# A change to a kernel

A Trainium2 kernel in Tile. Each change is traced through the code before it is run; then its result is given, and at the end why.

## The inputs

From the reference program:

~~~python
D_MODEL = 1024
BATCH = 1
SEQ = 512
DEPTH = 1
DEC_BATCH = 8
DEC_SEQ = 4
PAST_LEN = 256
PAGE_SIZE = 128
D_CONV = 512
CONV_WIDTH = 3
N_HEADS = 8
HEAD_DIM = 64
D_ATTN = N_HEADS * HEAD_DIM
Q_BLOCK = 128
N_GROUPS = 4
EXPERTS_PER_GROUP = 4
N_EXPERTS = N_GROUPS * EXPERTS_PER_GROUP
TOP_K = 2
D_EXPERT = 512
LN_EPS = 1e-5
DEEPNORM_ALPHA = (2 * DEPTH) ** 0.25
DEEPNORM_BETA = (8 * DEPTH) ** -0.25
N_IN = 3 * D_CONV + 3 * D_ATTN + N_HEADS + 2 * D_MODEL
SPLIT_POINTS = (D_CONV, 2 * D_CONV, 3 * D_CONV,
                3 * D_CONV + D_ATTN, 3 * D_CONV + 2 * D_ATTN, 3 * D_CONV + 3 * D_ATTN,
                3 * D_CONV + 3 * D_ATTN + N_HEADS, 3 * D_CONV + 3 * D_ATTN + N_HEADS + D_MODEL)
kernel_name = 'hybrid_conv_fox_hmoe_decode_step'
_drawn_inputs = setup_inputs
def setup_inputs(seed: int = 0) -> dict:
    key = jax.random.key(seed)
    ks = jax.random.split(key, 24)
    n_pages = PAST_LEN // PAGE_SIZE
    n_used = DEC_BATCH * n_pages
    n_pool = n_used + (n_used + 3) // 4
    f32 = jnp.float32
    nrm = lambda k, shape, s: jax.random.normal(k, shape, f32) * s
    page_table = jax.random.permutation(ks[0], n_pool)[:n_used].reshape(DEC_BATCH, n_pages).astype(jnp.int32)
    return {
        'x_prompt': nrm(ks[1], (BATCH, SEQ, D_MODEL), 1.0),
        'x_sample': nrm(ks[2], (DEC_BATCH, DEC_SEQ, D_MODEL), 1.0),
        'cache_k': nrm(ks[3], (DEPTH, n_pool, PAGE_SIZE, N_HEADS, HEAD_DIM), 1.0),
        'cache_v': nrm(ks[4], (DEPTH, n_pool, PAGE_SIZE, N_HEADS, HEAD_DIM), 1.0),
        'cache_logf': jax.nn.log_sigmoid(3.0 + nrm(ks[5], (DEPTH, n_pool, PAGE_SIZE, N_HEADS), 1.0)),
        'state_conv': nrm(ks[6], (DEPTH, DEC_BATCH, CONV_WIDTH - 1, D_CONV), 0.5),
        'page_table': page_table,
        'w_in': nrm(ks[7], (DEPTH, D_MODEL, N_IN), D_MODEL ** -0.5),
        'b_f': 3.0 + nrm(ks[8], (DEPTH, N_HEADS), 0.5),
        'conv_w': nrm(ks[9], (DEPTH, CONV_WIDTH, D_CONV), 0.5),
        'w_conv_out': nrm(ks[10], (DEPTH, D_CONV, D_MODEL), D_CONV ** -0.5),
        'w_attn_out': nrm(ks[11], (DEPTH, D_ATTN, D_MODEL), D_ATTN ** -0.5),
        'w_o': nrm(ks[12], (DEPTH, D_MODEL, D_MODEL), DEEPNORM_BETA * D_MODEL ** -0.5),
        'ln1_g': 1.0 + nrm(ks[13], (DEPTH, D_MODEL), 0.05),
        'ln1_b': nrm(ks[14], (DEPTH, D_MODEL), 0.02),
        'w_group': nrm(ks[15], (DEPTH, D_MODEL, N_GROUPS), D_MODEL ** -0.5),
        'w_router': nrm(ks[16], (DEPTH, D_MODEL, N_EXPERTS), D_MODEL ** -0.5),
        'w1': nrm(ks[17], (DEPTH, N_EXPERTS, D_MODEL, D_EXPERT), D_MODEL ** -0.5),
        'w3': nrm(ks[18], (DEPTH, N_EXPERTS, D_MODEL, D_EXPERT), D_MODEL ** -0.5),
        'w2': nrm(ks[19], (DEPTH, N_EXPERTS, D_EXPERT, D_MODEL), DEEPNORM_BETA * D_EXPERT ** -0.5),
        'ln2_g': 1.0 + nrm(ks[20], (DEPTH, D_MODEL), 0.05),
        'ln2_b': nrm(ks[21], (DEPTH, D_MODEL), 0.02),
    }
def setup_inputs(seed=0):
    import zlib
    import numpy as np
    out = dict(_drawn_inputs(seed))
    spreads = {}
    factors = {'cache_logf': 4.753, 'ln2_b': 2.755}
    for name, (base, spread) in spreads.items():
        noise = np.random.default_rng([zlib.crc32(name.encode()), seed]).standard_normal(out[name].shape)
        drawn = base * np.exp(spread * noise) if base else spread * noise
        out[name] = __import__('jax').numpy.asarray(drawn.astype(out[name].dtype))
    for name, factor in factors.items():
        out[name] = (out[name] * factor).astype(out[name].dtype)
    return out
~~~

## The kernel

This version passes the check below. Parts that the changes do not touch are left out, as marked.

~~~python
from contextlib import ExitStack
import concourse.bass as bass
import concourse.tile as tile
from concourse import mybir
from concourse._compat import with_exitstack
from concourse.masks import make_identity
import concourse._compat as _compat
def _quiet(msg, *args, **kwargs):
    kwargs.pop("level", None)
_compat.warn_once_per_call_stack = _quiet
_compat.log.warn_once_per_call_stack = _quiet
F32 = mybir.dt.float32
F32R = mybir.dt.float32r
BF = mybir.dt.bfloat16
F16 = mybir.dt.float16
I32 = mybir.dt.int32
AF = mybir.ActivationFunctionType
ALU = mybir.AluOpType
AX = mybir.AxisListType.X
PSUM = bass.MemoryType.PSUM
D = 1024
NPR = 512
NSM = 32
T = NPR + NSM
HT = T // 2
NT = 5
NH = 8
HD = 64
PG = 128
NE = 16
NG = 4
EG = 4
NR = NG + NE
DE = 512
EPS = 1e-5
ALPHA = 2.0 ** 0.25
CAP = 96
BIG = 1.0e30
FAR = 1024.0
NRB = 2
NPRE = 6
UN0 = 2
SB = 3
NE0 = 2
TAIL = """add20 add01 mean0- add11 mean1- add21 mean2- square0- gain0- square1- factor0- offset0- square2- out0s copy30
gain1- factor1- copy31 mean3- square3- offset1- out1a gain2- factor2- copy40 offset2- copy41 out2s mean4- square4- gain3-
factor3- offset3- out3s gain4- factor4- offset_half40 offset_half41"""
WB = 4
KC = 2
ORDER = (4, 0, 1, 2, 3)
RING = ["pre"] * NPRE + ["rawb"] * NRB + ["raw"] * 2 + ["whl"] * 4 + ["half"] * 6
LAG = 2
MID = 4
FIRST = (1, 2, 3, 0, 4)
WARM = 8
DIRECT = (0, 2)
LNP = (1, 3)
ZJOB = 2
WK = (6, 4, 7, 5, 3, 16, 3)
XF = 3
VCUT = (0, 2, 5, 8)
RV = (0,)
QK0 = 5
QK1 = 4
XW = 3
CW = 3
X1Q = "gggaa"
ZPE = (3, 4)
AHEAD = 5
THR0 = 20
YB = 2
NXG = 3
VW = 260
HELD = (13, 14)
GATED = (17, 18, 19, 20, 21)
C_XC, C_BG, C_CG, C_Q, C_K, C_V, C_FG, C_GA, C_GB = 0, 512, 1024, 1536, 2048, 2560, 3072, 3080, 4104
@with_exitstack
def layer_kernel(ctx: ExitStack, tc: tile.TileContext, i_, o_):
    nc = tc.nc
    mm = nc.tensor.matmul
# ... lines 81 to 108 left out
    def rows_of(t):
        return 128 if t < 4 else NSM
    x1d = tc.dram_tile([T, D], F32, name="x1d")
    acc = tc.dram_tile([T, D], F32, name="acc")
    cdr = tc.dram_tile([NH, NPR], F32, name="cdr")
    const = ctx.enter_context(tc.tile_pool(name="const", bufs=1))
    base_p = ctx.enter_context(tc.tile_pool(name="basep", bufs=1))
    psum = ctx.enter_context(tc.tile_pool(name="psum", bufs=1, space=PSUM))
    ph1 = ExitStack()
    p1 = ph1.enter_context(tc.tile_pool(name="p1", bufs=1))
    pha = ExitStack()
    pa = pha.enter_context(tc.tile_pool(name="pa", bufs=1, side="right"))
    def half(name, shape, dt=F32):
        return base_p.tile(shape, dt, name=name, tag="half", bufs=6)
    def halves_of(name, shape, dt=F32):
        return [half(f"{name}{a}", shape, dt) for a in range(2)]
    def ps_mm(name):
        return psum.tile([128, 2, 512], F32, name=name, tag="mm", bufs=2)
    def ps_s(name):
        return psum.tile([128, 512], F32, name=name, tag="s", bufs=2)
    def ps_t(name):
        return psum.tile([128, 4, 128], F32, name=name, tag="t", bufs=1)
    def ps_o(name):
        return psum.tile([128, 4, 128], F32, name=name, tag="o", bufs=1)
    def ps_4(name):
        return ps_s(name).rearrange("p (a b) -> p a b", a=4)
    def split(src, shape, name, eng=None, rnd=None):
        both = base_p.tile([128, 2] + shape[1:], F32R, name=name + "s", tag="whl", bufs=WB)
        h, l = both[:, 0], both[:, 1]
        if rnd:
            rnd.tensor_copy(h, src)
        else:
            nc.scalar.activation(h, src, AF.Copy)
        (eng or nc.vector).tensor_sub(l, src, h.bitcast(F32))
        return h, l
    def mm3(out, ah, al, bh, bl, first, last):
        mm(out, al, bh, start=first, stop=False)
        mm(out, ah, bl, start=False, stop=False)
        return mm(out, ah, bh, start=False, stop=last)
    onesb = const.tile([128, 128], BF, name="onesb")
    nc.vector.memset(onesb, 1.0)
    def keep_warm(out, n):
        for a in range(n):
            mm(out, onesb, onesb.unsqueeze(1).to_broadcast([128, 4, 128]), start=True, stop=True)
    keep_warm(ps_s("wake"), WARM)
    ident = const.tile([128, 128], F32, name="ident")
    make_identity(nc, ident)
    def f8(name, dt=F32, shape=None):
        return p1.tile(shape or [128, 4, T], dt, name=name, tag="f8", bufs=5)
    def raw_tile(name, w=256):
        return base_p.tile([128, 8, w], F32, name=name, tag="raw", bufs=2)
    def raw_in(c0, name, w=256):
        r = raw_tile(name, w)
        raw_ins.append(nc.sync.dma_start(r, w_in[:, :, c0:c0 + w]))
        return r
    raw_ins = []
    xa = [f8(f"xa{a}", shape=[128, 2, D]) for a in range(3)]
    def x_in(t):
        n = rows_of(t)
        nc.sync.dma_start(xa[t // 2][:n, t % 2], x_p[t * 128:(t + 1) * 128, :] if t < 4 else x_s)
# ... lines 169 to 177 left out
    bfb = pa.tile([128, NH], F32, name="bfb")
    nc.gpsimd.dma_start(bfb, i_["b_f"].to_broadcast([128, NH]))
    cw = p1.tile([128, 3, 4], F32, name="cw")
    nc.gpsimd.dma_start(cw, i_["conv_w"].rearrange("l j (f p) -> p (l j) f", p=128),
                        allow_slow_non_contiguous=True)
    st_sb = p1.tile([16, 512], F32, name="st_sb", tag="stsb")
    nc.gpsimd.dma_start(st_sb, st_rows)
    ptb = pa.tile([128, 16], I32, name="ptb")
    nc.gpsimd.dma_start(ptb, ptab.rearrange("n j -> (n j)").unsqueeze(0).to_broadcast([128, 16]))
    pt16 = pa.tile([16, 1], I32, name="pt16")
    for j in range(2):
        nc.gpsimd.dma_start(pt16[8 * j:8 * j + 8, :], ptab[:, j:j + 1])
    wrr = const.tile([128, 8, NR], F32, name="wrr")
    nc.gpsimd.dma_start(wrr[:, :, :NG], w_g)
    nc.gpsimd.dma_start(wrr[:, :, NG:], w_r)
    gb = const.tile([128, 2, 8], F32, name="gb")
# ... lines 194 to 211 left out
    smp = pa.tile([128, 8, NSM], F32, name="smp")
    sel = const.tile([128, NSM], F32, name="sel")
    halves = [(0, slice(0, HT)), (1, slice(HT, T))]
    def sample_rows(name, smp, w_of, n, part):
        pm = ps_mm(name)
        for i in range(2):
            for c in range(4):
                k = 2 * c + i
                mm(pm[32 * c:32 * c + 32, 0, :n], smp[:, k], w_of(k), start=i == 0, stop=i == 1,
                   skip_group_check=True)
        nc.scalar.activation(part[:, :n], pm[:, 0, :n], AF.Copy)
        mm(pm[:NSM, 1, :n], sel, part[:, :n], start=True, stop=True)
        return pm[:NSM, 1, :n]
    v = pa.tile([128, NT, 512], F32, name="v")
    zf = pa.tile([128, NT, NH], F32, name="zf")
# ... lines 227 to 229 left out
    for un in range(2):
# ... lines 231 to 239 left out
        def w_of(k):
            i = max(i for i in range(3) if cuts[i] <= k)
            return hl[i][0][:, k - cuts[i]], hl[i][1][:, k - cuts[i]]
        for t in (range(NT) if un == 0 else (4, 0, 1, 2, 3)):
# ... lines 244 to 259 left out
            else:
                part = pa.tile([128, VW], F32, name="vpart", tag="at_t", bufs=2)
# ... lines 262 to 270 left out
    lft = pa.tile([128, NT, NH], F32, name="lft")
    def fs(name):
        return pa.tile([128, NT * NH], F32, name=name)
    az, ez, u, lu = fs("az"), fs("ez"), fs("uz"), fs("lu")
    nc.scalar.activation(az, zz, AF.Abs)
    nc.scalar.activation(ez, az, AF.Exp, scale=-1.0)
    nc.vector.tensor_scalar(u, ez, 1.0, None, op0=ALU.add)
    ln_done = nc.scalar.activation(lu, u, AF.Ln)
    wtab = const.tile([128, 1], F32, name="wtab")
    with tc.issue_after(ln_done.ins):
        nc.scalar.activation(wtab, az[:, 0:1], AF.Exp, scale=0.0)
    nc.vector.tensor_scalar(lu, lu, 1e-30, None, op0=ALU.add)
    nc.vector.tensor_scalar(u, u, 1.0, 1e-30, op0=ALU.subtract, op1=ALU.add)
# ... lines 284 to 291 left out
    identb = const.tile([128, 128], BF, name="identb")
    nc.vector.tensor_copy(identb, ident)
    ones = pa.tile([128, 288], F32, name="ones")
    nc.gpsimd.memset(ones, 1.0)
    upto = pa.tile([128, 128], F32, name="upto")
    nc.gpsimd.affine_select(upto, ones[:, :128], pattern=[[1, 128]], compare_op=ALU.is_ge, fill=0.0,
                            base=0, channel_multiplier=-1)
    upto4 = pa.tile([NSM, NSM], F32, name="upto4")
    nc.gpsimd.affine_select(upto4.rearrange("p (n q) -> p n q", q=4),
                            upto[:NSM, :NSM].rearrange("p (n q) -> p n q", q=4), pattern=[[-4, 8], [0, 4]],
                            compare_op=ALU.is_ge, fill=0.0, base=0, channel_multiplier=1)
    cmask = pa.tile([128, 128], BF, name="cmask")
    nc.gpsimd.memset(cmask, 0.0)
    nc.gpsimd.affine_select(cmask, cmask, pattern=[[-1, 128]], compare_op=ALU.is_ge, fill=-BIG,
                            base=0, channel_multiplier=1)
    later = pa.tile([128, 128], F32, name="later")
    nc.gpsimd.affine_select(later, ones[:, :128], pattern=[[-1, 128]], compare_op=ALU.is_gt, fill=0.0,
                            base=0, channel_multiplier=1)
    before = const.tile([128, 128], BF, name="before")
    nc.gpsimd.affine_select(before, ones[:, :128], pattern=[[1, 128]], compare_op=ALU.is_gt, fill=0.0,
                            base=0, channel_multiplier=-1)
    rsel = pa.tile([NH, 4, NH, 4], F32, name="rsel")
    nc.gpsimd.affine_select(rsel, ones[:NH, :128].rearrange("p (a b c) -> p a b c", a=4, b=NH),
                            pattern=[[0, 4], [1, NH], [0, 4]], compare_op=ALU.is_equal, fill=0.0,
                            base=0, channel_multiplier=-1)
    prow = const.tile([128, 1], I32, name="prow")
    nc.gpsimd.iota(prow, pattern=[[0, 1]], base=0, channel_multiplier=1)
    pcol = const.tile([128, 1], F32, name="pcol")
    nc.vector.tensor_copy(pcol, prow)
    slot = const.tile([128, CAP], BF, name="slot")
    nc.gpsimd.iota(slot, pattern=[[1, CAP]], base=1, channel_multiplier=0,
                   allow_small_or_imprecise_dtypes=True)
    rn = pa.tile([128, 2], F32, name="rn")
    rni = pa.tile([128, 2], I32, name="rni")
# ... lines 326 to 328 left out
    coln = p1.tile([128, 2, 8, 4], F32, name="coln", tag="trc", bufs=2)
    nc.gpsimd.iota(coln[:, 0], pattern=[[1, 8], [0, 4]], base=0, channel_multiplier=0,
                   allow_small_or_imprecise_dtypes=True)
    nc.gpsimd.iota(coln[:, 1], pattern=[[0, 8], [1, 4]], base=0, channel_multiplier=0,
                   allow_small_or_imprecise_dtypes=True)
    smask = pa.tile([128, 2, 32], BF, name="smask")
    for g in range(2):
        a = p1.tile([128, 32], F32, name="sma", tag="tra", bufs=2)
        b = p1.tile([128, 32], F32, name="smb", tag="trb", bufs=2)
# ... lines 338 to 343 left out
    pgi = pa.tile([128, 16], I32, name="pgi")
# ... lines 345 to 347 left out
    def page(rows, x, slot_):
        nc.gpsimd.indirect_dma_start(out=pages[slot_ // 4][:, slot_ % 4], out_offset=None, in_=rows,
                                     in_offset=bass.IndirectOffsetOnAxis(ap=pgi[:, x:x + 1], axis=0))
    for x in range(8):
        page(ck_rows, x, x)
    def proj_steps(wh, wl, box, name="pj"):
        pm = ps_mm(name)
        for hf, cs in halves:
            for k in range(8):
                mm3(pm[:, hf, :HT], wh[:, k], wl[:, k], xth[k // 4][:, k % 4, cs], xtl[k // 4][:, k % 4, cs], k == 0, k == 7)
                if k == 3:
                    yield
            if hf == 0:
                yield
        box.append(pm[:, :, :HT])
    def proj(wh, wl):
        box = []
        for _ in proj_steps(wh, wl, box):
            pass
        return box[0]
    def h2(ap):
        return ap.rearrange("p (a b) -> p a b", a=2)
    def cols(raw, c, name):
        return split(raw[:, :, c * 128:(c + 1) * 128], [128, 8, 128], name)
    qT, kT = f8("qT"), f8("kT")
    def qk_steps(un):
        raws = [raw_in(c0 + 256 * un, "wqk") for c0 in (C_Q, C_K)]
        for c in range(2):
            for dst, raw, sc in ((qT, raws[0], HD ** -0.5), (kT, raws[1], 1.0)):
                box = []
                yield from proj_steps(*cols(raw, c, "wqk"), box)
                nc.scalar.activation(h2(dst[:, 2 * un + c]), box[0], AF.Copy, scale=sc)
                yield
    stT = p1.tile([128, 4, 16], F32, name="stT")
    ych, ycl = f8("ych", F32R), f8("ycl", F32R)
    ctl = p1.tile([128, 4, 2 + 16], F32, name="ctl")
    def conv_steps():
        for un in range(2):
# ... lines 386 to 389 left out
            for c in range(2):
# ... lines 391 to 393 left out
                cg = p1.tile([128, T], F32, name="cg", tag="tra", bufs=2)
# ... lines 395 to 399 left out
                U = p1.tile([128, 2 + NPR + 48], F32, name="U", tag="trb", bufs=2)
# ... lines 401 to 407 left out
                V = p1.tile([128, T], F32, name="V", tag="trc", bufs=2)
# ... lines 409 to 421 left out
            for c in range(2):
# ... lines 423 to 425 left out
                V = vs[c]
# ... lines 427 to 430 left out
    def run(gen, n=10 ** 9):
        for _ in range(n):
            if next(gen, run) is run:
                return
# ... lines 435 to 443 left out
    cq = pa.tile([128, 4, NH], F32, name="cq")
    nc.vector.tensor_copy(cq.rearrange("p t h -> p (t h)"), cpv[:, :32])
    esb = pa.tile([NH, NSM], F32, name="esb")
# ... lines 447 to 450 left out
    nege = pa.tile([NH, NSM], F32, name="nege")
# ... lines 452 to 460 left out
    cc = p1.tile([NH, NPR], F32, name="cc", tag="stsb")
# ... lines 462 to 464 left out
    def later_steps():
        yield from qk_steps(1)
        yield from conv_steps()
    rest = later_steps()
    OT = f8("OT")
    ckbs = {}
    qks = {}
    def scores(pr, i):
        if i == 0:
            ckbs[pr] = pa.tile([128, 2, NPR], F32, name="ckb", tag="ckb", bufs=2)
            for hh in range(2):
                nc.gpsimd.dma_start(ckbs[pr][:, hh], cdr[2 * pr + hh:2 * pr + hh + 1, :].to_broadcast([128, NPR]))
        if i == 1:
            both = base_p.tile([128, 2, 2, NPR], F32R, name="qks", tag="whl", bufs=WB)
# ... lines 479 to 484 left out
        nm = pa.tile([128, 3, 2], F32, name="nm", tag="nm", bufs=4)
# ... lines 486 to 499 left out
        for hh in range(2):
            S = Ss[hh]
            h = 2 * pr + hh
            tt = pa.tile([128, 512], F32, name="at_t", tag="at_t", bufs=2)
# ... lines 504 to 506 left out
            pp = pa.tile([128, 512], F32, name="at_p", tag="at_p", bufs=4)
# ... lines 508 to 514 left out
    def weights_t(i, pp):
        ptp = ps_mm("ptp")
        for hh in range(2):
            for j in range(i + 1):
                nc.tensor.transpose(ptp[:, hh, j * 128:(j + 1) * 128], pp[hh][:, j * 128:(j + 1) * 128], ident)
        pt = pa.tile([128, 2, 512], F32, name="at_pt", tag="at_pt", bufs=2)
        n = 128 * (i + 1)
        nc.scalar.activation(pt[:, :, :n], ptp[:, :, :n], AF.Copy)
        return pt
    def values(pr, i, pt):
        po = (ps_t if i % 2 else ps_o)("po")[:, 0]
        for j in range(i + 1):
            for hh in range(2):
                h = 2 * pr + hh
                mm(po[64 * hh:64 * hh + 64], v[:, j, h * HD:(h + 1) * HD], pt[:, hh, j * 128:(j + 1) * 128],
                   start=j == 0, stop=j == i, skip_group_check=True)
        nc.scalar.activation(OT[:, pr, i * 128:(i + 1) * 128], po, AF.Copy)
    jobs = [(pr, i) for pr in range(4) for i in range(4)]
    pp = scores(*jobs[0])
    for x, (pr, i) in enumerate(jobs):
        if x == 13:
            lg = pa.tile([16, PG, NH], F32, name="lg", tag="ckb", bufs=2)
            nc.gpsimd.indirect_dma_start(out=lg.rearrange("p a b -> p (a b)"), out_offset=None, in_=cf_rows,
                                         in_offset=bass.IndirectOffsetOnAxis(ap=pt16[:, 0:1], axis=0))
        if x == ZJOB:
            zero = p1.tile([128, 512], F32, name="zero", tag="stsb")
# ... lines 541 to 556 left out
    lt = pa.tile([128, 16, NH], F32, name="lt", tag="lt")
# ... lines 558 to 564 left out
    dd = pa.tile([128, 2, 64], F32, name="dd", tag="dd")
    nc.vector.tensor_copy(dd, dps[:, 0].rearrange("p (a b) -> p a b", a=2))
    for g in range(2):
        tg = NPR + 16 * g
        qbd = pa.tile([128, 4, 4, 32], F32, name="qbd", tag="at_t", bufs=2)
# ... lines 570 to 576 left out
        eqr = pa.tile([NH, 4, NH, 4], F32, name="eqr", tag="eqr")
# ... lines 578 to 581 left out
        dde = pa.tile([128, 2, 32, 4], F32, name="dde", tag="dde")
# ... lines 583 to 585 left out
        S = ps_s("Ss")
# ... lines 587 to 594 left out
        for j in range(2):
            kts = []
            for n in range(4):
# ... lines 598 to 602 left out
                if n % 2 == 0:
                    kts.append(pa.tile([128, 2, 4, 128], F32, name="kt", tag="at_pt", bufs=2))
# ... lines 605 to 611 left out
        nm = pa.tile([128, 3], F32, name="nms", tag="nm", bufs=4)
        nc.vector.tensor_reduce(nm[:, 0:1], S[:, :288], axis=AX, op=ALU.max, negate=True)
        pp = pa.tile([128, 288], F32, name="sp", tag="at_t", bufs=2)
# ... lines 615 to 623 left out
        pt = pa.tile([128, 3, 128], F32, name="spt", tag="at_pt", bufs=2)
# ... lines 625 to 636 left out
        so = pa.tile([128, 512], F32, name="so", tag="at_p", bufs=4)
# ... lines 638 to 650 left out
    for t in range(NT):
# ... lines 652 to 655 left out
        ko = pa.tile([128, 4, 128], F32, name="ko", tag="at_p", bufs=4)
# ... lines 657 to 664 left out
    cpo = p1.tile([2, 512], F32, name="cpo", tag="tra", bufs=2)
# ... lines 666 to 670 left out
    cso = p1.tile([16, 512], F32, name="cso", tag="tra", bufs=2)
    nc.vector.tensor_copy(cso, cps[:16].rearrange("p a b -> p (a b)"))
    nc.gpsimd.dma_start(cs_o, cso)
    def raw_4k(src, name, tag="raw"):
        r = base_p.tile([128, 4, 512], F32, name=name, tag=tag, bufs=2)
        nc.sync.dma_start(r, src)
        return r
    pha.close()
    pr_p = ctx.enter_context(tc.tile_pool(name="prp", bufs=1, side="right"))
# ... lines 680 to 682 left out
    def piece_of(e, j):
        if j < 4:
            return [2, 2, 512], [(w[:, e, j], i) for i, w in enumerate((w1, w3))]
        return [2, D], [(w2[:, e, 2 * (j - 4):2 * (j - 4) + 2], None)]
    def raw_e(e, j):
        if ring["e"]:
            assert ring["e"][0][0] == (e, j)
            return ring["e"].pop(0)[1]
        return raw_load(e, j)
    def raw_load(e, j):
# ... lines 693 to 699 left out
        elif kind == "pre":
            r = pr_p.tile(shape, F32, name=name, tag="pre", bufs=NPRE)
        elif kind == "raw":
            r = base_p.tile(shape, F32, name=name, tag="raw", bufs=2)
        elif kind == "whl":
            r = base_p.tile(shape, F32, name=name, tag="whl", bufs=WB)
        else:
            r = p2.tile(shape, F32, name=name, tag="rawb", bufs=NRB)
# ... lines 708 to 715 left out
        if behind is not None:
            for ld in lds:
                tc.add_manual_dep(ld.ins, behind.ins.name,
# ... lines 719 to 723 left out
    def branch(w_out, c_gate, sh, sl, first):
        late = []
        def output(f, e, wh, wl, c):
            m = mix[f // 4][:, f % 4]
            py = ps_mm("py")
            for hf, cs in halves:
                for k in range(4):
                    mm3(py[:, hf, :HT], wh[:, k, c * 128:(c + 1) * 128], wl[:, k, c * 128:(c + 1) * 128],
                        sh[:, k, cs], sl[:, k, cs], k == 0, k == 3)
            if first:
                nc.vector.tensor_mul(h2(m), h2(e), py[:, :, :HT])
            else:
                nc.vector.tensor_mul(h2(e), h2(e), py[:, :, :HT])
                nc.vector.tensor_add(m, m, e)
        for un in range(4):
# ... lines 739 to 745 left out
            for c in range(2):
# ... lines 747 to 749 left out
                e = p1.tile([128, T], F32, name="sg", tag=("tra", "trb", "trc")[f % 3], bufs=2)
# ... lines 751 to 773 left out
    p2 = ctx.enter_context(tc.tile_pool(name="p2", bufs=1))
    msm = p2.tile([128, 8, NSM], F32, name="msm", tag="soh", bufs=2)
# ... lines 776 to 778 left out
    xgs = []
    for b in range(NXG):
        xgs.append(p2.tile([128, D], F32, name=f"xg{b}"))
# ... lines 782 to 787 left out
    def lnw(i, w):
        for a, nm_ in enumerate((f"ln{i}_g", f"ln{i}_b")):
            nc.sync.dma_start(w[a], i_[nm_].to_broadcast([128, D]))
        return w
    wr3 = p2.tile([128, 2, 8, 32], F32, name="wr3", tag="xgh", bufs=1)
# ... lines 793 to 797 left out
    def small(name, shape, dt=F32):
        return p2.tile([128] + shape, dt, name=name)
    def bc(ap, k):
        return ap.unsqueeze(len(ap.shape)).to_broadcast(list(ap.shape) + [k])
    order = ORDER
    tokc = small("tokc", [NT, 2], BF)
    tokh = small("tokh", [NT], F16)
# ... lines 805 to 810 left out
    nc.gpsimd.affine_select(thr, thr, pattern=[[-1, 4], [1, 4]], compare_op=ALU.is_ge, fill=-2.0e-38,
                            base=0, channel_multiplier=0)
    cb = small("cb", [2, 32])
    stt = p2.tile([128, NT, 2, 6], F32, name="stt")
    mvs = p2.tile([128, NT, 5], F32, name="mvs")
    def ln_stats(z, n, t, a):
        nc.vector.bn_stats(stt[:n, t, a], z[:n, a * 512:(a + 1) * 512])
    def ln_scale(n, t):
        m = mvs[:n, t]
        nc.vector.bn_aggr(m[:, 0:2], stt[:n, t])
        i = nc.vector.tensor_scalar(m[:, 2:3], m[:, 1:2], EPS, None, op0=ALU.add)
        nc.scalar.activation(m[:, 2:3], m[:, 2:3], AF.Sqrt)
        nc.vector.reciprocal(m[:, 3:4], m[:, 2:3])
        return m, i
    warm = p2.tile([128, 1], F32, name="warm")
    nc.vector.memset(warm, 1.0)
    def warm_sqrt():
        nc.scalar.activation(warm, warm, AF.Sqrt)
# ... lines 829 to 833 left out
    lpart = p2.tile([128, NT, 128], F32, name="lpart", tag="xgl", bufs=1)
# ... lines 835 to 840 left out
    def parts_of(x, n, cm=None):
# ... lines 842 to 849 left out
        zT = p2.tile([128, 4, 128], F32, name="zT", tag=("hh", "hl")[x % 2], bufs=1)
# ... lines 851 to 867 left out
        dv = p2.tile([128, 5, 4, 4], F32, name="dv", tag="dv", bufs=2)
# ... lines 869 to 881 left out
    def ln1_out(x):
# ... lines 883 to 885 left out
        x1 = p2.tile([128, D], F32, name="x1", tag="y", bufs=YB) if x < NT - 1 else rsm
# ... lines 887 to 891 left out
            def pre(a, prev):
                cs = slice(512 * a, 512 * a + 512)
                with tc.issue_after(prev.ins):
                    return nc.vector.scalar_tensor_tensor(x1[:m, cs], res[t][:m, cs], sc[:, 0:1], ln_g[:m, cs],
                                                          op0=ALU.subtract, op1=ALU.mult)
            def post(a, prev):
                cs = slice(512 * a, 512 * a + 512)
                with tc.issue_after(prev.ins):
                    return nc.vector.scalar_tensor_tensor(x1[:m, cs], x1[:m, cs], sc[:, 3:4], ln_b[:m, cs],
                                                          op0=ALU.mult, op1=ALU.add)
# ... lines 902 to 915 left out
    for n in range(2):
# ... lines 917 to 922 left out
        for x in (FIRST if n == 0 else range(NT)):
            t = order[x]
            if (n, x) == (0, 3):
                ones2 = p2.tile([128, 128], F32, name="ones2", tag="soh", bufs=2)
                nc.gpsimd.memset(ones2, 1.0)
                wsum = p2.tile([128, 2, 32], F32, name="wsum", tag="dv", bufs=2)
# ... lines 929 to 942 left out
            else:
                part = p2.tile([128, 512], F32, name="opart", tag="su", bufs=1)
                po = sample_rows("pos", msm, lambda k: raw_o[2 * n + k // 4][:, k % 4], 512, part)
            nc.vector.scalar_tensor_tensor(res[t][:m, cs], res[t][:m, cs], ALPHA, po, op0=ALU.mult, op1=ALU.add)
            ln_stats(res[t], m, t, n)
            if n == 1:
                sc, agg_last = ln_scale(m, t)
                cm = p2.tile([128, NR], F32, name="cm", tag="cm", bufs=2)
# ... lines 951 to 957 left out
                def both(x=x, cm=cm):
                    parts_of(x, 1, cm)
                    if x < NT - 1:
                        ln1_out(x)
# ... lines 962 to 967 left out
    keep_warm(wk[0], WK[3])
    pos = small("pos", [NT, NE], BF)
    nc.vector.scalar_tensor_tensor(pos.rearrange(flat), pps[:, :NT * NE], 1.0, asf.rearrange(flat),
                                   op0=ALU.add, op1=ALU.mult)
    E0 = NE - KC
    yhl, ohT = {}, {}
    gat = small("gat", [NE])
    gat2 = small("gat2", [NE, 2])
    gix = small("gix", [NE], I32)
    onehot = {}
    def onehots(e):
        oh = p2.tile([128, NT, CAP], BF, name="soh", tag="soh", bufs=2)
        nc.vector.tensor_tensor(oh, slot.unsqueeze(1).to_broadcast([128, NT, CAP]), bc(pos[:, :, e], CAP),
                                op=ALU.is_equal)
        onehot[e] = oh
        return oh
    def gate_of(e, parts):
        nc.vector.tensor_reduce(gat[:CAP, e:e + 1], parts, axis=AX, op=ALU.add)
        if e < E0:
            nc.scalar.activation(gat2[64:, e, 0:1], gat[:64, e:e + 1], AF.Copy)
            for q in range(4):
                nc.scalar.activation(gat2[32 * q:32 * q + 32, e, 1:2], gat[64:96, e:e + 1], AF.Copy)
    def to_index(e, me):
        return nc.vector.tensor_scalar(gix[:CAP, e:e + 1], me, FAR, None, op0=ALU.add)
    def place(e):
        pmt = ps_s("pmt")
        oh = onehots(e)
        for x in range(NT):
            mm(pmt[:CAP, :5], oh[:, x], mv[:, x, e], start=x == 0, stop=x == NT - 1)
        me = p2.tile([CAP, 1], F32, name="me", tag="me", bufs=2)
        nc.vector.tensor_reduce(me, pmt[:CAP, 0:2], axis=AX, op=ALU.add)
        to_index(e, me)
        gate_of(e, pmt[:CAP, 2:5])
    def gather(e):
        return nc.gpsimd.indirect_dma_start(out=xgs[e % NXG][:CAP], out_offset=None, in_=x1d,
                                     in_offset=bass.IndirectOffsetOnAxis(ap=gix[:CAP, e:e + 1], axis=0),
                                     bounds_check=T - 1, oob_is_err=False)
    def place_early(e):
        oh = onehots(e)
        pm0 = ps_s("pm0")
        for x in range(NT):
            mm(pm0[:CAP, :1], oh[:, x], tokh[:, x:x + 1], start=x == 0, stop=x == NT - 1)
        return to_index(e, pm0[:CAP, :1]), gather(e)
    def gates_early(e):
        oh = onehot[e]
        pg0 = ps_s("pg0")
        for x in range(NT):
            mm(pg0[:CAP, :3], oh[:, x], mv[:, x, e, 2:5], start=x == 0, stop=x == NT - 1)
        gate_of(e, pg0[:CAP, :3])
    gix0, first = place_early(0)
    second = place_early(1)[1]
# ... lines 1019 to 1021 left out
    oh1 = small("oh1", [NT, NE])
    oh2 = small("oh2", [NT, NE])
    nc.vector.scalar_tensor_tensor(oh1, rank[:, :, NG:], 0.0, asf, op0=ALU.is_equal, op1=ALU.mult)
    nc.vector.tensor_sub(oh2, asf, oh1)
    pick = p2.tile([128, NT, NE], F32, name="pick", tag="dv", bufs=2)
    m1, m2, gm = small("m1", [NT]), small("m2", [NT]), small("gm", [NT])
    nc.vector.tensor_mul(pick, oh1, el)
    nc.vector.tensor_reduce(m1, pick, axis=AX, op=ALU.add)
    nc.vector.tensor_mul(pick, oh2, el)
    nc.vector.tensor_reduce(m2, pick, axis=AX, op=ALU.add)
    ge = small("ge", [NT, 4])
    nc.vector.tensor_mul(ge, goh, gl)
    nc.vector.tensor_reduce(gm, ge, axis=AX, op=ALU.add)
    nc.vector.tensor_sub(ge, gl, bc(gm, 4))
    nc.scalar.activation(ge, ge, AF.Exp)
    pg = small("pg", [NT])
    nc.vector.tensor_reduce(pg, ge, axis=AX, op=ALU.add)
    nc.vector.reciprocal(pg, pg)
    nc.vector.tensor_scalar(pg, pg, 1.0 / ALPHA, None, op0=ALU.mult)
    w2e = small("w2e", [NT])
    nc.vector.tensor_sub(w2e, m2, m1)
    nc.scalar.activation(w2e, w2e, AF.Exp)
    nc.scalar.activation(wtab, w2e[:, 0:1], AF.Silu, scale=0.0)
    wa = small("wa", [NT])
    nc.vector.tensor_scalar(wa, w2e, 1.0, None, op0=ALU.add)
    nc.vector.reciprocal(wa, wa)
    nc.vector.tensor_mul(wa, wa, pg)
    wb = small("wb", [NT])
    nc.vector.tensor_mul(wb, wa, w2e)
    gt = small("gt", [NT, NE])
    gr = p2.tile([128, NT, NE], F32, name="gr", tag="dv", bufs=2)
    nc.vector.tensor_mul(gt, oh1, bc(wa, NE))
    nc.vector.tensor_mul(gr, oh2, bc(wb, NE))
    nc.vector.tensor_add(gt, gt, gr)
    mv = small("mv5", [NT, NE, 5], BF)
    nc.vector.tensor_copy(mv[:, :, :, 0:2], tokc.unsqueeze(2).to_broadcast([128, NT, NE, 2]))
    nc.vector.tensor_copy(mv[:, :, :, 2], gt)
    nc.vector.tensor_sub(gr, gt, mv[:, :, :, 2])
    nc.vector.tensor_copy(mv[:, :, :, 3], gr)
    nc.vector.tensor_sub(gr, gr, mv[:, :, :, 3])
    nc.vector.tensor_copy(mv[:, :, :, 4], gr)
    over = small("over", [NT, NE])
    nc.vector.tensor_scalar(over, pos, float(CAP + 1), None, op0=ALU.is_ge)
    nc.vector.tensor_mul(over, over, gt)
    pmax = small("pmax", [1])
    nc.vector.tensor_reduce(pmax, pos.rearrange(flat), axis=AX, op=ALU.max)
# ... lines 1068 to 1074 left out
    def rows_by_two(xr):
        return xr.rearrange("c (j p r) -> c j r p", p=128, r=2)
    def x_t(e):
        x = p2.tile([128, 8, CAP], F32, name="xgT", tag=("xgh", "xgl")[e % 2], bufs=1)
# ... lines 1079 to 1085 left out
        for q in range(2):
            pp = (ps_t if q == 0 else ps_o)("xgT")
            for k in range(4):
                nc.tensor.transpose(pp[:, k, :CAP], rows_by_two(xgs[e % NXG])[:CAP, 2 * q + k // 2, k % 2],
                                    ident[:CAP, :CAP])
            sl = slice(4 * q, 4 * q + 4)
            if q:
                nc.vector.tensor_copy(x[:, sl], pp[:, :, :CAP])
            else:
                nc.scalar.activation(x[:, sl], pp[:, :, :CAP], AF.Copy)
        return x
    def up_round(g, pab, x, raws, ks):
        out = pab.rearrange("p a b -> p (a b)")[:, 256 * g:256 * g + 256].rearrange("p (a b f) -> p a b f", a=2, f=32)
        for k in ks:
            rhs = raws[k // 2][:, :, k % 2].rearrange("p a (b c f) -> p a b c f", c=4, f=32)
            for c in range(4):
                mm(out[32 * c:32 * c + 32], x[:, k, 32 * g:32 * g + 32], rhs[:, :, :, c], start=k == 0 and g != 1,
                   stop=k == 7, skip_group_check=True)
    def up(e, a, pab, x):
        for j in (2 * a, 2 * a + 1):
            raws = {j: raw_e(e, j)}
            for k in (2 * j, 2 * j + 1):
                for g in range(3):
                    up_round(g, pab, x, raws, (k,))
    def glu(pab):
        ab = pab.rearrange("p a b -> p (a b)")[:, :768].rearrange("p (s a c) -> p s a c", s=3, a=2)
        su = p2.tile([128, 3, 128], F32, name="su", tag="su", bufs=1)
        nc.scalar.activation(su, ab[:, :, 0], AF.Silu)
        nc.vector.tensor_mul(su, su, ab[:, :, 1])
        return su
    def h_t(su, tag="hh"):
        h = p2.tile([128, 4, CAP], F32, name="hT", tag=tag, bufs=1)
        h_done.append(nc.vector.transpose(h.rearrange("p b (g s) -> p g b s", g=3),
                                          su.rearrange("p g (b f) -> p g b f", b=4)))
        return h
    h_done = []
    pe_last = []
    def down_round(r, py, h, raws, ks):
        for k in ks:
            for q in range(4):
                g, c = (q % 2, 2 * (q // 2) + r) if r < 2 else (2, q)
                mm(py[32 * q:32 * q + 32, 256 * r:256 * r + 256], h[:, k, 32 * g:32 * g + 32],
                   raws[k // 2][:, k % 2, 256 * c:256 * c + 256], start=k == 0 and r != 1, stop=k == 3,
                   skip_group_check=True)
    def down(e, h):
        y = p2.tile([CAP, D], F32, name="y", tag="y", bufs=YB)
        py = ps_mm("py").rearrange("p a b -> p (a b)")
        for j in range(2):
            raws = {j: raw_e(e, 4 + j)}
            for k in (2 * j, 2 * j + 1):
                for r in range(3):
                    down_round(r, py, h, raws, (k,))
        nc.scalar.activation(y[:64, :512], py[:64, :512], AF.Copy, scale=gat[:64, e:e + 1])
        nc.scalar.activation(y[:64, 512:], py[64:, :512], AF.Copy, scale=gat2[64:, e, 0:1])
        for q in range(4):
            nc.scalar.activation(y[64:, 256 * q:256 * q + 256], py[32 * q:32 * q + 32, 512:768], AF.Copy,
                                 scale=gat2[32 * q:32 * q + 32, e, 1:2])
        nc.gpsimd.indirect_dma_start(out=acc, out_offset=bass.IndirectOffsetOnAxis(ap=gix[:CAP, e:e + 1], axis=0),
                                     in_=y, in_offset=None, bounds_check=T - 1, oob_is_err=False,
                                     compute_op=ALU.add)
    def down_raws(e):
        return [raw_e(e, 4 + j) for j in range(2)]
    def down_mm(py, raws, n, h, ks=range(4)):
        for k in ks:
            pe_last.append(mm(py[:CAP], h[:, k], raws[k // 2][:, k % 2, n * 512:(n + 1) * 512], start=k == 0,
                              stop=k == 3))
    def onehots_t(e):
        if not ohT:
            ohT["all"] = pr_p.tile([CAP, KC, NT, 128], F32R, name="ohT", tag="pre", bufs=NPRE)
        ohp = psum.tile([CAP, NT, 128], BF, name="ohp", tag="o", bufs=1)
        for x in range(NT):
            nc.tensor.transpose(ohp[:, x], onehot[e][:, x], identb)
        ohT[e] = ohT["all"][:, e - E0]
        nc.vector.tensor_copy(ohT[e], ohp)
    def keep_half(e, n, py):
        cs = slice(n * 512, (n + 1) * 512)
        yh, yl = yhl[e][:, 0, cs], yhl[e][:, 1, cs]
        return (nc.scalar.activation(yh, py, AF.Copy, scale=gat[:CAP, e:e + 1]),
                nc.vector.scalar_tensor_tensor(yl, py, gat[:CAP, e:e + 1], yh.bitcast(F32), op0=ALU.mult,
                                               op1=ALU.subtract))
    def down_kept(e, h):
        yhl[e] = p2.tile([CAP, 2, D], F32R, name="yhl", tag="rawb", bufs=NRB)
        raws = down_raws(e)
        for n in range(2):
            py = ps_s("py")
            down_mm(py, raws, n, h)
            keep_half(e, n, py[:CAP])
    nxt = x_t(0)
    keep_warm(wk[0], WK[6])
    su = None
    for e in range(NE):
        pab = ps_mm("pab")
        cur = nxt
        if e == NE - 1:
            ht = h_t(su)
        up(e, 0, pab, cur)
        if e == 0:
            for a in range(2):
                gates_early(a)
            for a in range(2, NXG + 1):
                place(a)
                gather(a)
        if su is not None and e < NE - 1:
            ht = h_t(su)
        if e + 1 < NE:
            nxt = x_t(e + 1)
# ... lines 1192 to 1211 left out
    def z_load(x):
        t = order[x]
        if x % 2 == 0:
            zt.append(pr_p.tile([128, 2, D], F32, name="z", tag="pre", bufs=NPRE))
        m = rows_of(t)
        z = zt[-1][:m, x % 2]
        if x in DIRECT:
            return
        nc.sync.dma_start(z, x1d[t * 128:t * 128 + m, :])
    def z_add(x):
        t = order[x]
        m = rows_of(t)
        z = zt[x // 2][:m, x % 2]
        if x in DIRECT:
            nc.sync.dma_start(z, acc[t * 128:t * 128 + m, :])
        else:
            nc.gpsimd.dma_start(z, acc[t * 128:t * 128 + m, :], accum_op=ALU.add)
    def z_part(x, e, ns=(0, 1)):
        m = rows_of(order[x])
        for n in ns:
            cs = slice(n * 512, (n + 1) * 512)
            mm(pz[x][n][:m], ohT[e][:, x, :m], yhl[e][:, 1, cs], start=e == E0, stop=False)
            pe_last.append(mm(pz[x][n][:m], ohT[e][:, x, :m], yhl[e][:, 0, cs], start=False,
                              stop=e == NE - 1 and x not in ZPE))
    pz = {}
    def z_bank(x):
        if x == 2:
            pz[x] = [(ps_t, ps_o)[n]("pz2").rearrange("p a b -> p (a b)") for n in range(2)]
        elif x == SB:
            pz[x] = [ps_s("pz3") for n in range(2)]
        else:
            p = ps_mm("pz")
            pz[x] = [p[:, n] for n in range(2)]
        for e in range(E0, NE - 1):
            z_part(x, e)
# ... lines 1247 to 1250 left out
    lw = pr_p.tile([128, 2, D], F32, name="lnw", tag="pre", bufs=NPRE)
# ... lines 1252 to 1258 left out
    junk = p2.tile([128, D], F32, name="junk", tag="y", bufs=YB)
    ws = [p2.tile([128, 8], F32, name=f"ws{t}") for t in range(NT)]
    eps2 = p2.tile([128, 1], F32, name="eps2")
    nc.gpsimd.memset(eps2, EPS / ALPHA ** 2)
    eps3 = p2.tile([128, 1], F32, name="eps3")
    nc.gpsimd.memset(eps3, -0.5 * EPS / ALPHA ** 2)
    class Rows:
        def __init__(self, t, z, keep=lambda i: i):
            m = rows_of(t)
            self.t, self.m, self.z, self.keep = t, m, z[:m], keep
            self.s, self.nm, self.q, self.r, self.v, self.f, self.s2 = (ws[t][:m, a:a + 1] for a in range(7))
        def half(self, n):
            return self.z[:, n * 512:(n + 1) * 512]
        def add(self, n, pz):
            self.keep(nc.vector.scalar_tensor_tensor(self.half(n), self.half(n), 1.0, pz[n][:self.m], op0=ALU.mult,
                                                     op1=ALU.add, accum_out=(self.s, self.s2)[n]))
        def copy(self, n, pz):
            self.keep(nc.scalar.activation(self.half(n), pz[n][:self.m], AF.Copy, accum_out=(self.s, self.s2)[n]))
        def mean(self):
            self.keep(nc.vector.tensor_scalar(self.nm, self.s, self.s2, -1.0 / D, op0=ALU.add, op1=ALU.mult))
        def square(self):
            self.keep(nc.scalar.activation(junk[:self.m], self.z, AF.Square, bias=self.nm, accum_out=self.q))
            self.keep(nc.scalar.activation(self.r, self.q, AF.Sqrt, bias=eps2[:self.m], scale=1.0 / D))
            self.keep(nc.scalar.activation(self.v, self.q, AF.Identity, bias=eps3[:self.m], scale=-0.5 / D))
        def factor(self):
            k = self.keep
            k(nc.vector.reciprocal(self.r, self.r))
            k(nc.vector.scalar_tensor_tensor(self.f, self.v, self.r, self.r, op0=ALU.mult, op1=ALU.mult))
            k(nc.vector.scalar_tensor_tensor(self.f, self.f, 1.5, self.r, op0=ALU.add, op1=ALU.mult))
        def gain(self):
            self.keep(nc.vector.scalar_tensor_tensor(self.z, self.z, self.nm, ln_g[:self.m], op0=ALU.add,
                                                     op1=ALU.mult))
        def offset(self):
            self.keep(nc.vector.scalar_tensor_tensor(self.z, self.z, self.f, ln_b[:self.m], op0=ALU.mult,
                                                     op1=ALU.add))
        def offset_half(self, n):
            self.keep(nc.vector.scalar_tensor_tensor(self.half(n), self.half(n), self.f,
                                                     ln_b[:self.m, n * 512:(n + 1) * 512], op0=ALU.mult, op1=ALU.add))
            dst = (y_p[self.t * 128:(self.t + 1) * 128] if self.t < 4 else y_s)[:, n * 512:(n + 1) * 512]
            self.keep((nc.sync, nc.scalar)[n].dma_start(dst, self.half(n)))
        def out(self, eng=nc.sync):
            self.keep(eng.dma_start(y_p[self.t * 128:(self.t + 1) * 128, :] if self.t < 4 else y_s, self.z))
    rows = [Rows(t, zt[x // 2][:, x % 2], tc.keep_in_program_order) for x, t in enumerate(order)]
    e = NE - 1
    yhl[e] = p2.tile([CAP, 2, D], F32R, name="yhl", tag="rawb", bufs=NRB)
    py = ps_s("py")
# ... lines 1305 to 1307 left out
    py = ps_s("py")
# ... lines 1309 to 1340 left out
    with tc.If(top > CAP):
        for e in range(E0, NE):
            yo = p2.tile([CAP, D], F32, name="yo", tag="xgl", bufs=1)
# ... lines 1344 to 1350 left out
        base = [bo[t // 2][:, t % 2] for t in range(4)] + [xgs[0]]
# ... lines 1352 to 1358 left out
        with tc.For_i(0, NE, 1) as e:
            gov = p2.tile([128, NT], F32, name="gov")
# ... lines 1361 to 1368 left out
            for n in range(2):
                wt = base_p.tile([128, 1, 4, 512], F32, name="wt2", tag="raw", bufs=2)
                nc.sync.dma_start(wt, w2[:, bass.ds(e, 1), :, n * 512:(n + 1) * 512])
                wdn.append(wt)
            for t in range(NT):
                m = rows_of(t)
                xt = p2.tile([128, D], F32, name="xt", tag="xgl", bufs=1)
                nc.sync.dma_start(xt[:m], x1d[t * 128:t * 128 + m, :])
                xT = p2.tile([128, 8, 128], F32, name="xoT", tag="xgh", bufs=1)
# ... lines 1378 to 1387 left out
                su = p2.tile([128, 512], F32, name="suo", tag="su", bufs=1)
# ... lines 1389 to 1393 left out
                hT = p2.tile([128, 4, 128], F32, name="hoT", tag="hh", bufs=1)
# ... lines 1395 to 1412 left out
_INS = ['x_prompt', 'x_sample', 'cache_k', 'cache_v', 'cache_logf', 'state_conv', 'page_table',
        'w_in', 'b_f', 'conv_w', 'w_conv_out', 'w_attn_out', 'w_o', 'ln1_g', 'ln1_b',
        'w_group', 'w_router', 'w1', 'w3', 'w2', 'ln2_g', 'ln2_b']
_OUTS = [((1, 512, 1024), 'float32'), ((8, 4, 1024), 'float32'),
# ... lines 1417 to 1419 left out
def kernel(**inputs):
# ... lines 1421 to 1427 left out
    for name in _INS:
        a = _np.ascontiguousarray(inputs[name])
        arrays[f"in_{name}_dram"] = a
        ins[name] = nc.dram_tensor(f"in_{name}_dram", a.shape, _mybir.dt.from_np(a.dtype), kind="ExternalInput").ap()
    for i, (shape, dtype) in enumerate(_OUTS):
        dt = _mybir.dt.from_np(_np.dtype(dtype))
        outs.append(nc.dram_tensor(f"out_{i}_dram", shape, dt, kind="ExternalOutput").ap())
# ... lines 1435 to 1439 left out
~~~

## The check

Each version is built for the chip and then run in the instruction-level simulator with its race detector on. The run must end, and the outputs must be finite and agree with the reference within bounds. A version can fail by a data race, a semaphore race, a deadlock, NaN or inf, wrong values, a read of memory that it has not written, or a refusal by the build. The simulator fills memory that was never written with NaN and refuses most reads of bytes that still belong to an earlier tile. Tile gives a tile its slot at its first write; tiles of one tag take their slots in the order in which the code first writes them, while other ready work may be reordered; a deadlock over slots is found when the kernel is built.

## Change 1, to the kernel above

~~~diff
--- before.py
+++ after.py
@@ -318,9 +318,11 @@
     nc.gpsimd.iota(prow, pattern=[[0, 1]], base=0, channel_multiplier=1)
     pcol = const.tile([128, 1], F32, name="pcol")
     nc.vector.tensor_copy(pcol, prow)
-    slot = const.tile([128, CAP], BF, name="slot")
-    nc.gpsimd.iota(slot, pattern=[[1, CAP]], base=1, channel_multiplier=0,
-                   allow_small_or_imprecise_dtypes=True)
+    slot = const.tile([128, 128], BF, name="slot")
+    for b, first_slot in enumerate((1, 65, 33)):
+        nc.gpsimd.iota(slot[:, 32 * b:32 * b + 32], pattern=[[1, 32]], base=first_slot, channel_multiplier=0,
+                       allow_small_or_imprecise_dtypes=True)
+    nc.gpsimd.memset(slot[:, 96:], -1.0)
     rn = pa.tile([128, 2], F32, name="rn")
     rni = pa.tile([128, 2], I32, name="rni")
     nc.vector.tensor_single_scalar(rni[:, 0:1], prow, 5, op=ALU.arith_shift_right)
@@ -976,51 +978,52 @@
     gix = small("gix", [NE], I32)
     onehot = {}
     def onehots(e):
-        oh = p2.tile([128, NT, CAP], BF, name="soh", tag="soh", bufs=2)
-        nc.vector.tensor_tensor(oh, slot.unsqueeze(1).to_broadcast([128, NT, CAP]), bc(pos[:, :, e], CAP),
+        oh = p2.tile([128, NT, 128], BF, name="soh", tag="soh", bufs=2)
+        nc.vector.tensor_tensor(oh, slot.unsqueeze(1).to_broadcast([128, NT, 128]), bc(pos[:, :, e], 128),
                                 op=ALU.is_equal)
         onehot[e] = oh
         return oh
     def gate_of(e, parts):
         nc.vector.tensor_reduce(gat[:CAP, e:e + 1], parts, axis=AX, op=ALU.add)
         if e < E0:
-            nc.scalar.activation(gat2[64:, e, 0:1], gat[:64, e:e + 1], AF.Copy)
+            for b in (0, 64):
+                nc.scalar.activation(gat2[b + 32:b + 64, e, 0:1], gat[b:b + 32, e:e + 1], AF.Copy)
             for q in range(4):
-                nc.scalar.activation(gat2[32 * q:32 * q + 32, e, 1:2], gat[64:96, e:e + 1], AF.Copy)
+                nc.scalar.activation(gat2[32 * q:32 * q + 32, e, 1:2], gat[32:64, e:e + 1], AF.Copy)
     def to_index(e, me):
-        return nc.vector.tensor_scalar(gix[:CAP, e:e + 1], me, FAR, None, op0=ALU.add)
+        return nc.vector.tensor_scalar(gix[:, e:e + 1], me, FAR, None, op0=ALU.add)
     def place(e):
         pmt = ps_s("pmt")
         oh = onehots(e)
         for x in range(NT):
-            mm(pmt[:CAP, :5], oh[:, x], mv[:, x, e], start=x == 0, stop=x == NT - 1)
-        me = p2.tile([CAP, 1], F32, name="me", tag="me", bufs=2)
-        nc.vector.tensor_reduce(me, pmt[:CAP, 0:2], axis=AX, op=ALU.add)
+            mm(pmt[:, :5], oh[:, x], mv[:, x, e], start=x == 0, stop=x == NT - 1)
+        me = p2.tile([128, 1], F32, name="me", tag="me", bufs=2)
+        nc.vector.tensor_reduce(me, pmt[:, 0:2], axis=AX, op=ALU.add)
         to_index(e, me)
         gate_of(e, pmt[:CAP, 2:5])
     def gather(e):
-        return nc.gpsimd.indirect_dma_start(out=xgs[e % NXG][:CAP], out_offset=None, in_=x1d,
-                                     in_offset=bass.IndirectOffsetOnAxis(ap=gix[:CAP, e:e + 1], axis=0),
+        return nc.gpsimd.indirect_dma_start(out=xgs[e % NXG], out_offset=None, in_=x1d,
+                                     in_offset=bass.IndirectOffsetOnAxis(ap=gix[:, e:e + 1], axis=0),
                                      bounds_check=T - 1, oob_is_err=False)
     def place_early(e):
         oh = onehots(e)
         pm0 = ps_s("pm0")
         for x in range(NT):
-            mm(pm0[:CAP, :1], oh[:, x], tokh[:, x:x + 1], start=x == 0, stop=x == NT - 1)
-        return to_index(e, pm0[:CAP, :1]), gather(e)
+            mm(pm0[:, :1], oh[:, x], tokh[:, x:x + 1], start=x == 0, stop=x == NT - 1)
+        return to_index(e, pm0[:, :1]), gather(e)
     def gates_early(e):
         oh = onehot[e]
         pg0 = ps_s("pg0")
         for x in range(NT):
-            mm(pg0[:CAP, :3], oh[:, x], mv[:, x, e, 2:5], start=x == 0, stop=x == NT - 1)
+            mm(pg0[:CAP, :3], oh[:, x, :CAP], mv[:, x, e, 2:5], start=x == 0, stop=x == NT - 1)
         gate_of(e, pg0[:CAP, :3])
     gix0, first = place_early(0)
     second = place_early(1)[1]
     keep_warm(wk[0], WK[4])
     gl = lgt[:, :, :NG]
     el = lgt[:, :, NG:]
-    oh1 = small("oh1", [NT, NE])
-    oh2 = small("oh2", [NT, NE])
+    picks = p2.tile([128, 2, NT, NE], F32, name="picks", tag="su", bufs=1)
+    oh1, oh2 = picks[:, 0], picks[:, 1]
     nc.vector.scalar_tensor_tensor(oh1, rank[:, :, NG:], 0.0, asf, op0=ALU.is_equal, op1=ALU.mult)
     nc.vector.tensor_sub(oh2, asf, oh1)
     pick = p2.tile([128, NT, NE], F32, name="pick", tag="dv", bufs=2)
@@ -1123,24 +1126,25 @@
     def down_round(r, py, h, raws, ks):
         for k in ks:
             for q in range(4):
-                g, c = (q % 2, 2 * (q // 2) + r) if r < 2 else (2, q)
+                g, c = (q // 2 * 2, 2 * (q % 2) + r) if r < 2 else (1, q)
                 mm(py[32 * q:32 * q + 32, 256 * r:256 * r + 256], h[:, k, 32 * g:32 * g + 32],
                    raws[k // 2][:, k % 2, 256 * c:256 * c + 256], start=k == 0 and r != 1, stop=k == 3,
                    skip_group_check=True)
     def down(e, h):
-        y = p2.tile([CAP, D], F32, name="y", tag="y", bufs=YB)
+        y = p2.tile([128, D], F32, name="y", tag="y", bufs=YB)
         py = ps_mm("py").rearrange("p a b -> p (a b)")
         for j in range(2):
             raws = {j: raw_e(e, 4 + j)}
             for k in (2 * j, 2 * j + 1):
                 for r in range(3):
                     down_round(r, py, h, raws, (k,))
-        nc.scalar.activation(y[:64, :512], py[:64, :512], AF.Copy, scale=gat[:64, e:e + 1])
-        nc.scalar.activation(y[:64, 512:], py[64:, :512], AF.Copy, scale=gat2[64:, e, 0:1])
+        for b in (0, 64):
+            nc.scalar.activation(y[b:b + 32, :512], py[b:b + 32, :512], AF.Copy, scale=gat[b:b + 32, e:e + 1])
+            nc.scalar.activation(y[b:b + 32, 512:], py[b + 32:b + 64, :512], AF.Copy, scale=gat2[b + 32:b + 64, e, 0:1])
         for q in range(4):
-            nc.scalar.activation(y[64:, 256 * q:256 * q + 256], py[32 * q:32 * q + 32, 512:768], AF.Copy,
+            nc.scalar.activation(y[32:64, 256 * q:256 * q + 256], py[32 * q:32 * q + 32, 512:768], AF.Copy,
                                  scale=gat2[32 * q:32 * q + 32, e, 1:2])
-        nc.gpsimd.indirect_dma_start(out=acc, out_offset=bass.IndirectOffsetOnAxis(ap=gix[:CAP, e:e + 1], axis=0),
+        nc.gpsimd.indirect_dma_start(out=acc, out_offset=bass.IndirectOffsetOnAxis(ap=gix[:, e:e + 1], axis=0),
                                      in_=y, in_offset=None, bounds_check=T - 1, oob_is_err=False,
                                      compute_op=ALU.add)
     def down_raws(e):
@@ -1154,7 +1158,7 @@
             ohT["all"] = pr_p.tile([CAP, KC, NT, 128], F32R, name="ohT", tag="pre", bufs=NPRE)
         ohp = psum.tile([CAP, NT, 128], BF, name="ohp", tag="o", bufs=1)
         for x in range(NT):
-            nc.tensor.transpose(ohp[:, x], onehot[e][:, x], identb)
+            nc.tensor.transpose(ohp[:, x], onehot[e][:, x, :CAP], identb)
         ohT[e] = ohT["all"][:, e - E0]
         nc.vector.tensor_copy(ohT[e], ohp)
     def keep_half(e, n, py):
~~~

### Trace

1. The hunks, in order.
- `slot` grows from [128, 96] to [128, 128] bf16: three iotas (bases 1, 65, 33) into columns 0:32, 32:64, 64:96, and a GpSimd memset of -1.0 into 96:128.
- `onehots`: `oh` (tag "soh", bufs 2) becomes [128, 5, 128].
- `gate_of`: new partition ranges for the copies into `gat2`.
- `to_index`, `place`, `gather`, `place_early`: `gix`, `pmt`, `pm0` (PSUM tag "s"), `me` and `xgs[e % NXG]` are used on all 128 partitions.
- `gates_early`: `oh[:, x, :CAP]`.
- `oh1`, `oh2` become halves of `picks` (tag "su", bufs 1).
- `down_round`: new map (g, c).
- `down`: `y` becomes [128, D] (tag "y"), new copy ranges, and the scatter takes all of `y` and `gix[:, e]`.
- `onehots_t`: transposes `[:, x, :CAP]`.

2. `slot`. Columns 0:32 hold 1..32, columns 32:64 hold 65..96, columns 64:96 hold 33..64, and columns 96:128 hold -1. All are exact in bf16. The four GpSimd writes cover disjoint columns and together every column, and none reads another's output. `pos` is `(pps + 1) * asf`, a count times an assignment mask, so it is not -1. Columns 96:128 of `oh` are therefore 0, while columns 0:96 still match positions 1..96 once each, in a permuted order. The overflow test `pos >= CAP + 1` is untouched by the permutation.

3. Index path. `mm(pmt[:, :5], oh[:, x], mv[:, x, e])` has a 128-column stationary operand and writes 5 fp32 columns on 128 partitions of one bank, with `start=x == 0`. Rows 96:128 come out 0, so `me` is 0 and `gix = 0 + FAR = 1024`. That exceeds `bounds_check=T - 1` = 543, and `oob_is_err=False` keeps it from being an error. `pm0` in `place_early` runs the same way for experts 0 and 1. `gix` is `small("gix", [NE], I32)`, a [128, 16] tile, so column e is now written on every partition before `gather(e)` reads it. The gather writes `xgs`, [128, D], and the rows with index 1024 are out of range. `x_t` reads only `[:CAP]`; its lines 1079 to 1085 are left out. `gat[:CAP]` is reduced from `pmt[:CAP, 2:5]` or `pg0[:CAP, :3]`, both written. `onehots_t` transposes a [128, 96] slice into `ohp[:, x]`, [96, 128], and shapes agree. `ohT`, `yhl` and `gat` all index by column of `slot`, so the kept experts 14 and 15 see one consistent permutation.

4. `picks`. Could the single "su" slot deadlock? Earlier holders are the two `opart` tiles, read by `sample_rows` before routing. `picks` is written by the `scalar_tensor_tensor` into half 0 and `tensor_sub` into half 1, and last read at `tensor_mul(gr, oh2, bc(wb, NE))`. The next holder is `su` in `glu`, after the first `up`. No read of `picks` depends on `glu`, so the slot passes on without a cycle. Its 2·5·16·4 = 640 bytes fit under `opart`'s 2048. On space: "soh" was sized by `msm` at 1024 bytes and becomes 5·128·2 = 1280, adding 512 over two slots; removing `oh1` and `oh2` frees 640; `slot` adds 64. The net is about zero.

5. `down_round`, by hand. For r in {0, 1}: q=0 gives g=0, c=r; q=1 gives g=0, c=2+r; q=2 gives g=2, c=r; q=3 gives g=2, c=2+r. For r=2: g=1, c=q. So `py[0:32, :512]` is group 0, columns 0:512, and `py[32:64, :512]` is group 0, columns 512:1024. `py[64:96]` and `py[96:128]` hold the same for group 2. `py[32q:32q+32, 512:768]` is group 1, columns 256q onward. Rounds 0 and 1 share bank 0 and round 2 sits in bank 1. The Trainium skill, "PSUM — Partial Sum Buffer", states that a first matmul clears the written-bits of the whole bank on its quadrants, and that a later group on disjoint columns without the flag overwrites where bits are clear. At k=0, r=0 clears, r=1 (`r != 1` removes start) overwrites columns 256:512, and r=2 clears bank 1. For k=1..3 all accumulate. Sums are right.

6. Gates. `gat2[32:64, e, 0]` = `gat[0:32]` and `gat2[96:128, e, 0]` = `gat[64:96]`; `gat2[32q.., e, 1]` = `gat[32:64]`. In `down`, b=0 writes `y[0:32, :512]` with `gat[0:32]` and `y[0:32, 512:]` from `py[32:64]` with `gat2[32:64, e, 0]`. For b=64 it writes `y[64:96]` from `py[64:96]` and `py[96:128]` with `gat[64:96]` and `gat2[96:128, e, 0]`. The q loop writes `y[32:64]` with group 1's gate. Every scale read was written by `gate_of` for e < 14, and each scale starts on the partition of its input. All ranges are 32 partitions starting at 0, 32, 64 or 96. Row p of `y` for p < 96 is slot column p with its own gate, matching `gix[p]`.

7. Who writes `y[96:128]`? The writes of step 6 cover partitions 0:32, 64:96 and 32:64. `py[96:128]` lands in `y[64:96, 512:]` and `y[32:64, 768:]`, never in rows 96:128. No memset is added. The scatter has `in_=y, in_offset=None`, so its source pattern now names all 128 partitions, 32 × 4096 bytes of them unwritten under this tile.

8. What do those bytes hold? Tag "y" has two slots. Before `down(0)` they are taken by the `x1` tiles of `ln1_out`, [128, D], for x = 0..3 with `ORDER = (4, 0, 1, 2, 3)`: token tiles 4, 0, 1, 2 with 32, 128, 128, 128 rows. The order of those calls is in lines left out, but four tiles alternate over two slots, so each slot receives two and at most one of them has 32 rows. Both slots thus hold `x1` data in partitions 96:128. The `y` of expert 0 inherits bytes of an earlier tile, and so does every later `y` through expert 13.

9. Does the bounds check close it? The index 1024 removes the write into `acc` for those rows, so the values in `acc` would be right if the run went on. The check applies to the destination index; the source is a direct pattern over the whole tile. The Trainium skill does not say whether the source row of an out-of-range index is read, or how the simulator checks it. Before the change, `y` was [CAP, D] and fully written, so out-of-range slots only had written source rows. No printed line narrows the source or fills those rows, and the suspicion stays open.

10. Weighing. Steps 2 to 6 close on shapes, flags, gates and slots, and no build refusal follows from the printed lines. The one open fault is the scatter in the first `down`, whose source covers `y[96:128]`, still owned by an `x1` tile. It occurs on every schedule. The simulator is expected to refuse that read at expert 0. The version passes only if the source rows of skipped indices are never read or checked.

Verdict before the run: it reads memory that it has not written, or goes out of bounds (chance of passing: 27 in 100).

### Result

The version read memory that it had not written, or went out of bounds.

~~~text
RuntimeError: Attempt to read data for sbuf tensor y_5301 (id: 417) accessed memory that's potentially conflicting with
  - x1_4725 (line 888, id: 372)
~~~

## Trying a fix

Steps 7 to 9 found it: `y_5301` is the scatter's [128, D] source, and `x1_4725`, line 888, is the earlier "y" tile whose bytes remain in rows 96:128. Those rows need a write before each scatter; zeroing them keeps the 128-row scatter, where narrowing it would undo it.

~~~diff
--- before.py
+++ after.py
@@ -1133,4 +1133,5 @@
     def down(e, h):
         y = p2.tile([128, D], F32, name="y", tag="y", bufs=YB)
+        nc.gpsimd.memset(y[CAP:], 0.0)
         py = ps_mm("py").rearrange("p a b -> p (a b)")
         for j in range(2):
~~~

With the memset, rows 96:128 join the three 32-row ranges that the activations fill, so all of `y` is written in every `down`. Index 1024 still keeps the zeros out of `acc`. No space is added. The memset may become the first write that waits for the slot, but the earlier holder's scatter does not depend on it, so no cycle forms. A fault in left-out lines, or in the permutation, remains possible. Chance of passing: 88 in 100.

The patched version passed the check.

The run confirms that rows 96:128 were the missing write and that no second fault that the check finds lay behind them; the patched version was not run on a chip. In the first two `down` calls the earlier holder of the slot is an `x1` tile and not a scattered `y`; the pass shows no deadlock there either. The patch cures the fault and keeps the 128-row scatter. It gives up no part of the change, but adds a GpSimd memset in every `down` call, whose slot wait and completion precede that scatter. Since the index of those rows stays out of range, the memset gives the scatter's source defined bytes and is not meant to change any row of `acc`. No run tested the other hunks alone.

## Why change 1 failed

The deciding rule is the check's refusal of a read of bytes that still belong to an earlier tile; the run shows that it covers source rows whose index fails `bounds_check`. Before the change `y` had `CAP` = 96 rows, all written by the copies, so every source row was the tile's own. On a chip the stale rows likely never reach `acc`, their index being out of range (not run).

The trace in hindsight. Step 7 decided it, and step 8 named the earlier owner that the message confirms. Step 8 rested on left-out lines for the order of the `ln1_out` calls and the rows written into `x1`, step 2 for the meaning of `pps` and `asf`, step 3 for `x_t`. The result settles the doubt of step 9 for the simulator. The patched version keeps `slot`, `picks`, `gate_of` and `down_round` as changed, which supports steps 2 to 6 in the simulator.

To carry over. When a change widens what an instruction reads of a tile, the source of an indirect scatter included, list who writes each partition under that tile's name before the read; in a scatter the simulator checks source rows whose index fails `bounds_check` too.
